# A change to a kernel

A Trainium2 kernel in Tile. Each change is traced through the code before it is run; then its result is given, and at the end why.

## The inputs

From the reference program:

~~~python
D_MODEL = 1024
BATCH = 1
SEQ = 1024
DEPTH = 2
GRID_W = 64
CTX_LEN = 256
EPS = 1e-6
N_BRANCH = 4
BRANCH_W = D_MODEL // 4
MLA_HEADS = 4
MLA_NOPE = 64
MLA_ROPE = 32
MLA_V = 64
MLA_QK = MLA_NOPE + MLA_ROPE
Q_LORA = 256
KV_LORA = 128
ROPE_THETA = 10000.0
Q_BLOCK = 128
S5_GROUP = 16
S5_GROUPS = BRANCH_W // S5_GROUP
S5_STATE = 64
LRU_BLOCKS = 4
LRU_BLOCK_W = BRANCH_W // LRU_BLOCKS
LRU_CONV = 4
LRU_C = 8.0
POOL_WINDOWS = (2, 4, 8, 16)
POOL_GROUP_W = BRANCH_W // len(POOL_WINDOWS)
OFF_KROPE = KV_LORA
OFF_S5 = OFF_KROPE + MLA_ROPE
OFF_LRU = OFF_S5 + BRANCH_W
OFF_CQ = OFF_LRU + BRANCH_W
OFF_POOL = OFF_CQ + Q_LORA
OFF_GATE = OFF_POOL + BRANCH_W
OFF_MERGE = OFF_GATE + N_BRANCH * BRANCH_W
IN_W = OFF_MERGE + N_BRANCH * D_MODEL
IN_SPLITS = (OFF_KROPE, OFF_S5, OFF_LRU, OFF_CQ, OFF_POOL, OFF_GATE, OFF_MERGE)
MEM_W = OFF_CQ
MEM_SPLITS = (OFF_KROPE, OFF_S5, OFF_LRU)
kernel_name = 'hybrid_mla_s5_rglru_pool_diffusion_block'
~~~

The reference program's inputs, by name, type and shape:

~~~text
x: float32 [1, 1024, 1024]
c: float32 [1, 1024]
ctx: float32 [1, 256, 1024]
c_ctx: float32 [1024]
w_ada: float32 [2, 1024, 3072]
b_ada: float32 [2, 3072]
norm_g: float32 [2, 1024]
w_in: float32 [2, 1024, 6304]
mla_q_norm: float32 [2, 256]
mla_kv_norm: float32 [2, 128]
mla_w_uq: float32 [2, 256, 384]
mla_w_ukv: float32 [2, 128, 512]
mla_q_gain: float32 [2, 96]
mla_k_gain: float32 [2, 96]
s5_a_re: float32 [2, 2, 16, 64]
s5_a_im: float32 [2, 2, 16, 64]
s5_log_dt: float32 [2, 2, 16]
s5_b_re: float32 [2, 2, 16, 64, 16]
s5_b_im: float32 [2, 2, 16, 64, 16]
s5_c_re: float32 [2, 2, 16, 16, 64]
s5_c_im: float32 [2, 2, 16, 16, 64]
s5_d: float32 [2, 256]
s5_w_glu: float32 [2, 256, 256]
lru_conv_w: float32 [2, 4, 256]
lru_conv_b: float32 [2, 256]
lru_lambda: float32 [2, 2, 256]
lru_w_a: float32 [2, 2, 4, 64, 64]
lru_b_a: float32 [2, 2, 256]
lru_w_x: float32 [2, 2, 4, 64, 64]
lru_b_x: float32 [2, 2, 256]
pool_w: float32 [2, 4, 64, 64]
pool_b: float32 [2, 256]
pool_scale: float32 [2, 256]
w_branch: float32 [2, 4, 256, 1024]
w_out: float32 [2, 1024, 1024]
~~~

## The kernel

This version passes the check below. Parts that the changes do not touch are left out, as marked.

~~~python
import math
from contextlib import ExitStack
from itertools import chain
import numpy as np
import concourse.bass as bass
import concourse.tile as tile
from concourse import mybir
F32 = mybir.dt.float32
F32R = mybir.dt.float32r
I32 = mybir.dt.int32
AF = mybir.ActivationFunctionType
ALU = mybir.AluOpType
AX = mybir.AxisListType
PSUM = bass.MemoryType.PSUM
DRAM = bass.MemoryType.DRAM
D = 1024
NK = 8
NCTX = 256
NLAT = 1024
NT = NCTX + NLAT
DEPTH = 2
EPS = 1e-6
HEADS = 4
QSCALE = 96.0 ** -0.5
CH = [(0, 256), (256, 512), (768, 512)]
SC = 192
MLA, S5B, LRUB, POOLB = 0, 1, 2, 3
ORDER = [POOLB, LRUB, MLA, S5B]
BSCALE = {MLA: 0.25, S5B: 0.0625, LRUB: 0.25, POOLB: 0.25}
V_BADA, V_G, V_QN, V_KVN, V_QG, V_KG, V_KRG = 0, 24, 32, 34, 35, 37, 38
V_D, V_CW, V_CB, V_LAM, V_BA, V_BX, V_PB, V_PS = 39, 41, 49, 51, 55, 59, 63, 65
NV = 67
def view(ap, *dims):
    total = int(np.prod(dims))
    ap = ap[:, 0:total]
    if len(dims) == 1:
        return ap
    names = "abcd"[:len(dims)]
    return ap.rearrange(f"p ({' '.join(names)}) -> p {' '.join(names)}", **dict(zip(names, dims)))
def bc(ap, shape):
    return ap.to_broadcast(shape)
def col3(ap):
    return ap.rearrange("p (a b) -> p a b", b=1)
class Net:
    def __init__(self, nc, tc, I, out, ctx):
        self.nc, self.tc, self.I, self.out = nc, tc, I, out
        self.uid = 0
        pool = lambda name, bufs, **kw: ctx.enter_context(tc.tile_pool(name=name, bufs=bufs, **kw))
        self.pk = pool("keep", 1)
        self.wraw, self.whl = pool("wraw", 2), pool("whl", 4)
        self.stream, self.chain = pool("stream", 3), pool("chain", 2)
        self.psg, self.pss, self.psm, self.psp = (
            pool(n, b, space=PSUM) for n, b in (("psg", 2), ("pss", 3), ("psm", 2), ("psp", 1)))
        self.dp = pool("dram", 1, space=DRAM)
    def name(self, s):
        self.uid += 1
        return f"{s}{self.uid}"
    def phase(self, name):
        return self.tc.tile_pool(name=self.name(name), bufs=1, reuse_waits="tile")
    def t(self, pool, tag, n, bufs=None, dt=F32):
        kw = {} if bufs is None else {"bufs": bufs}
        return pool.tile([128, n], dt, tag=tag, name=self.name(tag), **kw)
    def st(self, n=512):
        return self.stream.tile([128, 512], F32, tag="st", name=self.name("st"))[:, 0:n]
    def sc(self, n=512):
        return self.chain.tile([128, 512], F32, tag="sc", name=self.name("sc"))[:, 0:n]
    def ps(self):
        return self.psm.tile([128, 512], F32, tag="m", name=self.name("pm"))
    def pg(self):
        return self.psg.tile([128, 512], F32, tag="g", name=self.name("pg"))
    def pS(self):
        return self.pss.tile([128, 512], F32, tag="s", name=self.name("pS"))
    def pP(self):
        return self.psp.tile([128, 512], F32, tag="p", name=self.name("pP"))
    def dram(self, shape, nm):
        return self.dp.tile(list(shape), F32, name=self.name(nm))
    def dma(self, out, in_):
        self.nc.sync.dma_start(out=out, in_=in_)
    def hp(self, off=6000):
        return self.tc.high_priority(offset=off)
    def tt(self, out, a, b, op, eng=None):
        (eng or self.nc.vector).tensor_tensor(out=out, in0=a, in1=b, op=op)
    def stt(self, out, a, s, b, op0, op1):
        self.nc.vector.scalar_tensor_tensor(out=out, in0=a, scalar=s, in1=b, op0=op0, op1=op1)
    def ts(self, out, a, s1, s2, op0, op1, eng=None):
        kw = {} if op1 is None else {"op1": op1}
        (eng or self.nc.vector).tensor_scalar(out=out, in0=a, scalar1=s1, scalar2=s2, op0=op0, **kw)
    def act(self, out, a, func, bias=None, scale=1.0, accum=None):
        kw = {}
        if bias is not None:
            kw["bias"] = bias
        if accum is not None:
            kw["accum_out"] = accum
        self.nc.scalar.activation(out=out, in_=a, func=func, scale=scale, **kw)
    def mm(self, out, lhsT, rhs, start=True, stop=True):
        self.nc.tensor.matmul(out=out, lhsT=lhsT, rhs=rhs, start=start, stop=stop)
    def tr(self, out, in_, ident):
        self.nc.tensor.transpose(out=out, in_=in_, identity=ident)
    def rsqrt(self, y, v, t):
        self.ts(y.bitcast(I32), v.bitcast(I32), -0.5, 1597463007.0, ALU.mult, ALU.add)
        for _ in range(3):
            self.tt(t, y, y, ALU.mult)
            self.stt(t, t, -0.5, v, ALU.mult, ALU.mult)
            self.stt(y, t, 1.5, y, ALU.add, ALU.mult)
    def split(self, hi, lo, src, eng=None):
        self.act(hi, src, AF.Copy)
        self.tt(lo, src, hi.bitcast(F32), ALU.subtract, eng)
    def gain_split(self, hi, lo, src, gain):
        self.act(hi, src, AF.Identity, scale=gain)
        self.stt(lo, src, gain, hi.bitcast(F32), ALU.mult, ALU.subtract)
    def load_w(self, src, nk, small=False):
        m = src.shape[1] // nk
        out = []
        with self.hp():
            for i in range(0, nk * m, 512):
                n = min(512, nk * m - i)
                raw = self.wraw.tile([128, 512], F32, tag="wr", name=self.name("wr"))
                th, tl, w, kw = ("wph", "wpl", 256, {"bufs": 2}) if small else ("wh", "wl", 512, {})
                hi = self.whl.tile([128, w], F32R, tag=th, name=self.name(th), **kw)
                lo = self.whl.tile([128, w], F32R, tag=tl, name=self.name(tl), **kw)
                self.dma(raw[:, 0:n], src[:, i:i + n])
                self.split(hi[:, 0:n], lo[:, 0:n], raw[:, 0:n])
                out += [(hi[:, c:c + m], lo[:, c:c + m]) for c in range(0, n, m)]
        return out
    def gemm(self, ps, w, xh, xl):
        n, last = 0, len(w) * 3 - 1
        for k, (hi, lo) in enumerate(w):
            for a, b in ((lo, xh), (hi, xl), (hi, xh)):
                self.mm(ps, a, b(k), n == 0, n == last)
                n += 1
    def hgemm(self, w, ci, m=128, ps=None):
        s0, n = CH[ci]
        ps = self.pg() if ps is None else ps
        self.gemm(ps[0:m, 0:n], w, lambda k: self.Hh[:, k, s0:s0 + n], lambda k: self.Hl[:, k, s0:s0 + n])
        return ps[0:m, 0:n]
    def prologue(self):
        nc, I = self.nc, self.I
# ... lines 138 to 153 left out
        ms(k[32:64, 6:7], 0.0)
        self.ones, self.halfpi, self.halves, self.sgn = k[:, 0:1], k[:, 1:2], k[:, 2:4], k[:, 4:5]
        self.qmask = [k[:, 5:6], k[:, 6:7]]
        self.vec = []
        for l in range(DEPTH):
            a = self.t(pk, f"vec{l}", NV)
            self.dma(a, I["vec"][l])
            self.vec.append(a)
        self.mod = [view(self.t(pk, f"mod{l}", 48), 24, 2) for l in range(DEPTH)]
        cv, t = self.t(pk, "cv", 16), self.sc(16)
        self.dma(cv, I["cvec"])
        self.act(t, cv, AF.Tanh, scale=0.5)
        self.stt(cv, t, 1.0, cv, ALU.add, ALU.mult)
        ch = view(self.t(pk, "chl", 32, dt=F32R), 8, 4)
        self.split(ch[:, :, 0:2], ch[:, :, 2:4], view(cv, 8, 2))
        self.cact = ch
    def ada(self, l, c, bank):
        pt = bank()
        for k in range(NK):
            with self.hp():
                raw = self.wraw.tile([128, 512], F32, tag="wr", name=self.name("wa"))
                hi = self.whl.tile([128, 512], F32R, tag="wh", name=self.name("wah"))
                lo = self.whl.tile([128, 512], F32R, tag="wl", name=self.name("wal"))
                self.dma(raw, self.I["w_ada"][l, c, k])
                self.split(hi, lo, raw)
            for i, w in enumerate((lo, hi)):
                self.mm(pt[0:4], self.cact[:, k], w, k == 0 and i == 0, k == NK - 1 and i == 1)
            yield
        row = self.st()
        self.act(row[0:4], pt[0:4], AF.Copy)
        yield
        pq = bank()
        for i in range(4):
            self.tr(pq[:, 4 * i:4 * i + 4], row[0:4, 128 * i:128 * i + 128], self.ident[0:4, 0:4])
        self.ada_end(l, 4 * c, 4, pq)
        yield
    def ada_first(self, i, pool):
        for c in (i // 2, 2 + i // 2):
            cols = slice(256 * (i % 2), 256 * (i % 2) + 256)
            bank = self.pP()
            pt, pq = bank[0:4, 0:256], bank[:, 256:264]
            for k in range(0, NK, 2):
                raw, hi, lo = self.t(pool, "wa", 512, 8), self.t(pool, "wah", 512, 4, F32R), self.t(pool, "wal", 512, 4, F32R)
                self.dma(view(raw, 2, 256), self.I["w_ada"][0, c, k:k + 2].rearrange("k p n -> p k n")[:, :, cols])
                self.split(hi, lo, raw, self.nc.gpsimd if i > 0 and k < 4 else None)
                for d in range(2):
                    for w in (lo, hi):
                        self.mm(pt, self.cact[:, k + d], w[:, 256 * d:256 * d + 256], k + d == 0 and w is lo, k + d == NK - 1 and w is hi)
            row = self.st()
            self.act(row[0:4, 0:256], pt, AF.Copy)
            for t in range(2):
                self.tr(pq[:, 4 * t:4 * t + 4], row[0:4, 128 * t:128 * t + 128], self.ident[0:4, 0:4])
            self.ada_end(0, 4 * c + 2 * (i % 2), 2, pq)
    def ada_end(self, l, f, n, pq):
        col = lambda v: bc(col3(self.vec[l][:, v:v + n]), [128, n, 2])
        mo = self.mod[l][:, f:f + n]
        pq = view(pq, n, 4)
        self.stt(mo, pq[:, :, 0:2], 0.5, col(V_BADA + f), ALU.mult, ALU.add)
        self.stt(mo, pq[:, :, 2:4], 0.5, mo, ALU.mult, ALU.add)
        if 8 <= f < 16:
            self.stt(mo, mo, 1.0, col(V_G + f - 8), ALU.add, ALU.mult)
    def stats(self, ci, parts, pool, R):
        s0, n = CH[ci]
        nt = n // 128
        pt = self.ps()
        for t in range(nt):
            for i, p in enumerate(parts):
                self.mm(pt[:, t:t + 1], p[:, t * 128:(t + 1) * 128], self.ones, i == 0, i == len(parts) - 1)
        sm = self.t(pool, "nsm", 12, 3)
        v, y, w = sm[:, 0:nt], sm[:, 4:4 + nt], sm[:, 8:8 + nt]
        self.ts(v, pt[:, 0:nt], 1.0 / D, EPS, ALU.mult, ALU.add)
        self.rsqrt(y, v, w)
        yield
        rv = view(self.t(pool, "rv", 512), nt, 128)
        self.nc.vector.tensor_copy(out=rv, in_=bc(col3(y), [128, nt, 128]))
        pr = self.ps()
        for t in range(nt):
            self.tr(pr[:, t * 128:(t + 1) * 128], rv[:, t], self.ident)
        self.act(R[:, s0:s0 + n], pr[:, 0:n], AF.Copy)
        yield
    def build_h(self, l, ci, x, R, ks):
        s0, n = CH[ci]
        who = 1 if ci == 0 else 0
        for k in ks:
            tmp = self.st(n)
            A = self.mod[l][:, 8 + k, who:who + 1]
            B = self.mod[l][:, k, who:who + 1]
            hi = self.Hh[:, k, s0:s0 + n]
            self.stt(tmp, x[:, k], A, R[:, s0:s0 + n], ALU.mult, ALU.mult)
            self.act(hi, tmp, AF.Identity, bias=B)
            self.stt(self.Hl[:, k, s0:s0 + n], tmp, B, hi.bitcast(F32), ALU.add, ALU.subtract)
    def tok_sums(self, out, parts, ones):
        pt = self.pP()
        nt = parts[0].shape[1] // 128
        c = ones.shape[1]
        for t in range(nt):
            for i, p in enumerate(parts):
                self.mm(pt[:, t * c:(t + 1) * c], p[:, t * 128:(t + 1) * 128], ones, i == 0, i == len(parts) - 1)
        src = pt[:, 0:nt * c]
        if c > 1:
            src = src.rearrange("p (a b) -> p a b", b=c)
        self.nc.vector.tensor_copy(out=out, in_=src)
    def mla_in(self, l, pa):
        I, vec = self.I, self.vec[l]
        ckv = view(self.t(pa, "lat", 2 * NT, dt=F32R), 2, NT)
        kz = view(self.t(pa, "lat2", 2 * NT), 2, NT)
        m = {"sums": view(self.t(pa, "sums", 30), 3, 10), "ckv": ckv, "krT": kz[:, 0], "zg": kz[:, 1], "rope": self.t(pa, "rope", NT)}
        self.dma(m["rope"], I["rope"])
        sv = m["sums"]
        bank = iter([self.pg, self.pg, self.pS, self.pS, self.pS, self.ps])
        ws = [self.load_w(w, NK) for w in (I["w_in"][l, 0], I["w_kr"][l])]
        for part, ci in [(0, 1), (1, 1), (0, 0), (1, 0), (0, 2), (1, 2)] if l > 0 else [(p, ci) for p in range(2) for ci in (1, 2, 0)]:
            s0, n = CH[ci]
            cols = slice(s0, s0 + n)
            ps = self.hgemm(ws[part], ci, 64 if part else 128, next(bank)())
            sq = self.sc(n)
            with self.hp():
                if part == 0:
                    self.gain_split(ckv[:, 0, cols], ckv[:, 1, cols], ps, vec[:, V_KVN:V_KVN + 1])
                    self.act(sq, ps, AF.Square)
                else:
                    self.stt(m["krT"][0:64, cols], ps, vec[0:64, V_KRG:V_KRG + 1], m["rope"][0:64, cols], ALU.mult, ALU.mult)
                    self.act(sq[0:32], ps[0:32], AF.Square)
            rows = 32 if part else 128
            self.tok_sums(sv[:, part, s0 // 128:(s0 + n) // 128], [sq[0:rows]], self.ones[0:rows])
        return m
    def mla_kv(self, l, m, pa):
        nc, I, vec = self.nc, self.I, self.vec[l]
        sv, ckv, krT, zg = m["sums"], m["ckv"], m["krT"], m["zg"]
        sel = self.t(pa, "sel", 128)
        (knh, knl), (wvh, wvl) = self.load_w(I["w_ukv"][l], 2)
        self.dma(sel[0:64], I["sel"])
        st = self.t(pa, "mst", 192)
        rkv, r2, tmp = st[:, 0:10], st[:, 10:20], st[:, 20:30]
        zk, rkh = (st[:, a:a + 40].rearrange("p (t h) -> p t h", h=4) for a in (32, 72))
        z2r = st[:, 112:192].rearrange("p (t h r) -> p t h r", h=4, r=2)
# ... lines 290 to 294 left out
        for s0, n in CH:
            ps = self.pS()[:, 0:n]
            self.mm(ps, sel[0:64], krT[0:64, s0:s0 + n])
            self.act(rb[:, s0:s0 + n], ps, AF.Copy)
        for pr in range(2):
            for s0, n in CH:
                ps = self.pS()[:, 0:n]
                wp = slice(pr * 128, pr * 128 + 128)
                self.gemm(ps, [(knh[:, wp], knl[:, wp])], lambda k: ckv[:, 0, s0:s0 + n], lambda k: ckv[:, 1, s0:s0 + n])
                sq = self.sc(n)
                self.act(sq, ps, AF.Square)
                self.act(zg[:, s0:s0 + n], ps, AF.Identity, scale=vec[:, V_KG:V_KG + 1])
                self.tok_sums(zk[:, s0 // 128:(s0 + n) // 128, 2 * pr:2 * pr + 2], [sq], self.halves)
            z2, rk2 = (a[:, :, 2 * pr:2 * pr + 2] for a in (zk, rkh))
            sn2 = z2r[:, :, 2 * pr, :]
# ... lines 310 to 317 left out
            for a in range(2):
                h = 2 * pr + a
                no, ro = (slice(0, 64), slice(64, 128)) if a == 0 else (slice(64, 128), slice(0, 64))
                for s0, n in CH:
                    nt, t0 = n // 128, s0 // 128
                    kb = view(self.t(pa, "kb", 512, 2), nt, 2, 64)
                    src = z2r[:, t0:t0 + nt, h].rearrange("p t (r c) -> p t r c", c=1)
                    self.act(kb, bc(src, [128, nt, 2, 64]), AF.Copy)
                    ps = self.pS()
                    for t in range(nt):
                        self.tr(ps[:, t * 128:(t + 1) * 128], kb[:, t].rearrange("p a b -> p (a b)"), self.ident)
                    o = self.sc(n)
# ... lines 330 to 341 left out
    def cq_in(self, l, m, lat, pa):
# ... lines 343 to 345 left out
        for f in range(2):
            w = self.load_w(self.I["w_in"][l, 1 + f], NK)
            for ci in lat:
                s0, n = CH[ci]
                ps = self.hgemm(w, ci)
                sq = self.sc(n)
                with self.hp():
                    self.gain_split(m["cq"][0][:, f, s0:s0 + n], m["cq"][1][:, f, s0:s0 + n], ps, vec[:, V_QN + f:V_QN + f + 1])
                    self.act(sq, ps, AF.Square)
                self.tok_sums(cqs[:, f, s0 // 128:(s0 + n) // 128], [sq], self.ones)
        t0 = CH[lat[0]][0] // 128
        self.tt(sv[:, 2, t0:], cqs[:, 0, t0:], cqs[:, 1, t0:], ALU.add)
    def mla_q(self, l, m, lat, pa):
        I, vec, sv, (cqh, cql), rope = self.I, self.vec[l], m["sums"], m["cq"], m["rope"]
# ... lines 360 to 363 left out
        for h in range(HEADS):
# ... lines 365 to 369 left out
            for ci in lat:
                s0, n = CH[ci]
                ps = self.pS()[:, 0:n]
                self.gemm(ps, w[a::2], lambda f: cqh[:, f, s0:s0 + n], lambda f: cql[:, f, s0:s0 + n])
                sq, q = self.sc(n), self.sc(n)
                self.act(sq, ps, AF.Square)
                self.act(q[no], ps[no], AF.Identity, scale=qg[no])
                self.stt(q[ro], ps[ro], qg[ro], rope[ro, s0:s0 + n], ALU.mult, ALU.mult)
                self.tok_sums(qv[:, 0, s0 // 128:(s0 + n) // 128, h:h + 1].rearrange("p a b -> p (a b)"), [sq], self.qmask[a])
                self.dma(m["qD"][h][:, s0:s0 + n], q)
        z, y, w = qv[:, 0, t0:], qv[:, 1, t0:], qv[:, 2, t0:]
        nt = 10 - t0
        self.ts(tmp[:, t0:], sv[:, 2, t0:], EPS / 256, EPS * EPS, ALU.mult, ALU.add)
        self.ts(z, z, 1.0 / 96, None, ALU.mult, None)
        self.tt(z, z, bc(col3(tmp[:, t0:]), [128, nt, 4]), ALU.add)
        self.rsqrt(y, z, w)
        self.ts(z, y, QSCALE, None, ALU.mult, None)
        m["scale"] = qv[:, 0]
    def attention(self, m, lat, oD, pt_):
        nc = self.nc
        scale = m["scale"]
        for h in range(HEADS):
# ... lines 392 to 400 left out
            for q0 in starts:
# ... lines 402 to 407 left out
                for b in range(2):
                    P, sm = self.t(pt_, "P", NT, 4), self.t(pt_, "sm", 12, 4)
                    Ps.append(P)
                    cs = list(range(0, nk, 512))
                    mx3, su3 = sm[:, 0:len(cs)], sm[:, 4:4 + len(cs)]
                    mx, nb, su, rs = sm[:, 3:4], sm[:, 8:9], sm[:, 9:10], sm[:, 10:11]
                    Ss = []
                    for i, c0 in enumerate(cs):
                        n = min(512, nk - c0)
                        S = self.pS()[:, 0:n]
                        Ss.append(S)
                        for j, (a, k) in enumerate(((1, 0), (0, 1), (0, 0))):
                            self.mm(S, qt[:, a, b * 128:(b + 1) * 128], kt[:, k, c0:c0 + n], j == 0, j == 2)
                        nc.vector.tensor_reduce(out=mx3[:, i:i + 1], in_=S, axis=AX.X, op=ALU.max)
                    nc.vector.tensor_reduce(out=mx, in_=mx3, axis=AX.X, op=ALU.max)
                    sc = scale[:, q0 // 128 + b, h:h + 1]
                    self.ts(nb, mx, sc, -1.0, ALU.mult, ALU.mult)
                    for i, c0 in enumerate(cs):
                        n = min(512, nk - c0)
                        self.act(P[:, c0:c0 + n], Ss[i], AF.Exp, bias=nb, scale=sc, accum=su3[:, i:i + 1])
# ... lines 428 to 432 left out
                for kp in range(npair):
                    T = self.ps()
                    for i in range(2):
                        for b in range(2):
                            c = (2 * kp + i) * 128
                            self.tr(T[:, (2 * i + b) * 128:(2 * i + b + 1) * 128], Ps[b][:, c:c + 128], self.ident)
                    pt = view(self.t(pt_, "pt", 1024, 3, F32R), 2, 512)
                    self.split(pt[:, 0], pt[:, 1], T)
                    for i in range(2):
                        k = 2 * kp + i
                        for j in range(2):
                            self.mm(po[:, 0:256], vt[:, k], pt[:, j, i * 256:(i + 1) * 256], k == 0 and j == 0, k == 2 * npair - 1 and j == 1)
                for b in range(2):
                    self.tr(po[0:64, 256 + 128 * b:384 + 128 * b], rn[:, b], self.ident)
# ... lines 447 to 451 left out
    def lru_in(self, l, pa):
        vec, out = self.vec[l], []
        segs = [(0, 256, 0), (256, 1024, 259)]
        for f in range(2):
            w = self.load_w(self.I["w_in"][l, 3 + f], NK)
            xp = self.t(pa, "xp", 1312, 2)
            for c in (0, 258, 259, 1285):
# ... lines 459 to 466 left out
            for s0, n, p0 in segs:
# ... lines 468 to 470 left out
                for k in range(1, 4):
                    self.stt(o, xp[:, p0 + k:p0 + k + n], cw(k), o, ALU.mult, ALU.add)
            out.append(xl)
        return out
    def lru(self, l, xls, oD, outs, pa, pr):
        nc, I, vec = self.nc, self.I, self.vec[l]
        sp = self.t(pa, "lsp", 36)
        lam = vec[:, V_LAM:V_LAM + 4]
        e, z, z2, acc, p4, m4 = (sp[:, 4 * i:4 * i + 4] for i in range(6))
        hba = sp[:, 24:32]
        self.stt(e, lam, -1.0, lam, ALU.mult, ALU.max)
# ... lines 482 to 485 left out
        self.tt(z2, z, z, ALU.mult)
        nc.vector.memset(acc, 1.0 / 17)
        for d in (15, 13, 11, 9, 7, 5, 3, 1):
            self.tt(acc, acc, z2, ALU.mult)
            self.ts(acc, acc, 1.0 / d, None, ALU.add, None)
        self.tt(acc, acc, z, ALU.mult)
        self.ts(z2, lam, -1.0, 0.0, ALU.mult, ALU.max)
        self.stt(acc, acc, 2.0, z2, ALU.mult, ALU.add)
        self.ts(p4, acc, 4.0, None, ALU.mult, None)
        self.ts(m4, acc, -4.0, None, ALU.mult, None)
        self.ts(hba, vec[:, V_BA:V_BA + 8], 0.5, None, ALU.mult, None)
        wg = self.t(pa, "wg", 1024)
        self.dma(wg, I["w_lru"][l])
        wgv = view(wg, 2, 2, 2, 128)
        for f in range(2):
            xl = xls[f]
            y = self.t(pr, "ly", NT)
            for d in range(2):
# ... lines 504 to 506 left out
                for s0, n in CH:
                    for g, dst in ((0, tr), (1, ti)):
                        ps = self.ps()[:, 0:n]
                        self.mm(ps, wgv[:, d, g, f], xl[:, s0:s0 + n])
                        self.act(dst[:, s0:s0 + n], ps, AF.Tanh, bias=hba[:, 4 * g + c:4 * g + c + 1], scale=0.5)
                self.act(a, tr, AF.Exp, bias=col(m4), scale=col(m4))
                self.act(th, tr, AF.Tanh, bias=col(p4), scale=col(p4))
                self.act(tr, a, AF.Square)
                self.stt(th, tr, 1.0, th, ALU.add, ALU.mult)
                self.act(th, th, AF.Sqrt, scale=0.25)
# ... lines 517 to 529 left out
    def pool_in(self, l, lat, pa):
        out = []
        for f in range(2):
            w = self.load_w(self.I["w_in"][l, 5 + f], NK)
            xp = self.t(pa, "xp", 1312, 2)
            for c, n in ((0, 8), (264, 16), (1304, 8)):
                self.nc.gpsimd.memset(xp[:, c:c + n], 0.0)
            for ci in lat:
# ... lines 538 to 540 left out
                with self.hp():
                    self.act(xp[:, off:off + n], ps, AF.Copy)
            out.append(xp)
        return out
    def pool(self, l, xps, oD, lat, pa, pr):
        nc, I, vec = self.nc, self.I, self.vec[l]
# ... lines 547 to 551 left out
        segs = [(0, 256, 8)] if 0 in lat else []
        segs.append((256, 1024, 280))
        W = 1312
        b = 0 if 0 in lat else 272
        g = nc.gpsimd
        for f in range(2):
# ... lines 558 to 579 left out
            for ci in lat:
                s0, n = CH[ci]
                ps = self.ps()[:, 0:n]
                self.mm(ps, wp[:, f * 128:(f + 1) * 128], p[:, s0:s0 + n])
                o = p[:, s0:s0 + n]
                self.act(o, ps, AF.Identity, scale=vec[:, V_PS + f:V_PS + f + 1], bias=bs[:, f:f + 1])
                self.dma(oD[f][:, s0:s0 + n], o)
    def s5_in(self, l, pr):
        uF, uD = self.dram((256, 8, SC), "uF"), self.dram((16, 8, 16, SC), "uD")
        for f in range(2):
            w = self.load_w(self.I["w_in"][l, 7 + f], NK)
            sv = view(self.t(pr, f"l{3 + f}", 8 * SC), 8, SC)
            for ci in range(3):
# ... lines 593 to 600 left out
            for g in range(8):
                self.dma(uD[8 * f + g].rearrange("s i c -> i s c"), sv[16 * g:16 * g + 16])
        return uF, uD
    def cmul(self, o_re, o_im, a_re, a_im, b_re, b_im, t1, t2, eng=None):
        self.tt(t1, a_re, b_re, ALU.mult, eng)
        self.tt(t2, a_im, b_im, ALU.mult, eng)
        self.tt(o_re, t1, t2, ALU.subtract, eng)
        self.tt(t1, a_re, b_im, ALU.mult, eng)
        self.tt(t2, a_im, b_re, ALU.mult, eng)
        self.tt(o_im, t1, t2, ALU.add, eng)
    def s5_head(self, l, p5):
        nc, I = self.nc, self.I
# ... lines 613 to 616 left out
        are, aim, ldt, dt, mag, th, r, t1, t2, sn, cs, abr, abi, u_r, u_i, den, x1 = (sm[:, 16 * i:16 * i + 16] for i in range(17))
# ... lines 618 to 664 left out
        F_, B_ = slice(0, 64), slice(64, 128)
        for i, src in enumerate((pr, pi)):
            v.tensor_copy(out=ao[F_, i], in_=src[F_, :, 0:8][:, :, ::-1])
            v.tensor_copy(out=ao[B_, i], in_=src[B_, :, 0:8])
# ... lines 669 to 679 left out
        for (w_r, w_i), last in (((un[:, 0, :, 0:17], un[:, 1, :, 0:17]), 16), ((un[:, 0, :, 17:29], un[:, 1, :, 17:29]), 11)):
# ... lines 681 to 685 left out
            for k in (1, 2, 4, 8):
                c = min(k, last - k)
                q1, q2 = (tp[:, 128 * i:128 * i + 16 * c].rearrange("p (g t) -> p g t", t=c) for i in range(2))
                self.cmul(w_r[:, :, k + 1:k + 1 + c], w_i[:, :, k + 1:k + 1 + c], w_r[:, :, 1:c + 1], w_i[:, :, 1:c + 1],
                          bc(w_r[:, :, k:k + 1], [128, 16, c]), bc(w_i[:, :, k:k + 1], [128, 16, c]), q1, q2)
        return {"ao": ao, "un": un, "fr": fr, "fi": fi, "rho": rho}
    def s5(self, l, uF, uD, oD, lat, p5):
        nc, I = self.nc, self.I
# ... lines 694 to 697 left out
        F_, B_ = slice(0, 64), slice(64, 128)
        ctx_out = 0 in lat
        c0 = 0 if ctx_out else 32
        G = 2
        n = G * SC
        mats = I["s5p"][l][:, 48:1072].rearrange("p (k g i) -> p k g i", k=4, g=16)
        for q in range(16 // G):
# ... lines 705 to 725 left out
            wcv = view(wc, 2, G, 16, 8).rearrange("p k g i t -> p k g t i")
            for i, (x, y, z, w_, op, dst) in enumerate(((0, bbr, 1, bbi, ALU.subtract, rqr), (0, bbi, 1, bbr, ALU.add, rqi))):
                self.tt(m1, e4(x), b4(y), ALU.mult, g)
                self.tt(m2, e4(z), b4(w_), ALU.mult)
# ... lines 730 to 737 left out
            self.tt(wcv[:, 1], m2, m1, ALU.subtract)
            pt = self.pS()
            for gg in range(G):
                for k in range(2):
                    self.tr(view(pt, G, 2, 128)[:, gg, k], ev[:, k, gg].rearrange("p t i -> p (t i)"), self.ident)
            self.act(wb, pt, AF.Copy)
            pt = self.pS()
            pv = view(pt, 2, G, 16)
            for gg in range(G):
                for w_ in range(2):
                    for i, (src, c_) in enumerate(((rqr, cre), (rqi, nci))):
                        self.mm(pv[:, w_, gg], src[:, gg, 8 * w_:8 * w_ + 8].rearrange("p t i -> p (t i)"), c_[:, gg], i == 0, i == 1)
            gt = self.t(p5, "y12", 64)
            self.act(gt, pt[:, 0:64], AF.Copy)
            gD = self.dram((256, 32), "s5g")
            self.dma(gD.rearrange("(w p) c -> p w c", w=2), view(gt, 2, 32))
# ... lines 754 to 774 left out
            for gg in range(G):
                ps = view(self.pS(), 2, SC)
                for k in range(2):
                    self.mm(ps[:, k], wbv[:, gg, k], u[:, gg])
                self.act(xv[:, :, gg], ps, AF.Copy)
            m1, m2 = view(tm, 2, G, SC)[:, 0], view(tm, 2, G, SC)[:, 1]
# ... lines 781 to 788 left out
            for k in range(2):
                for gg in range(G):
# ... lines 791 to 793 left out
                    v.tensor_tensor_scan(out=b[B_][:, ::-1], data0=decay[B_], data1=a[B_][:, ::-1], initial=0.0,
                                         op0=ALU.mult, op1=ALU.add)
            for k, op in enumerate((ALU.add, ALU.subtract)):
                self.tt(m1, xv[:, k], dr, ALU.mult)
                self.tt(m2, xv[:, 1 - k], di, ALU.mult, g)
# ... lines 799 to 808 left out
            for gg in range(G):
                ps = self.pS()[:, c0:160]
                self.mm(ps, wkv[:, gg], u[:, gg, c0:160], True, False)
                self.mm(ps, wcm[:, 0, gg], rv[:, 0, gg, c0:160], False, False)
                self.mm(ps, wcm[:, 1, gg], rv[:, 1, gg, c0:160], False, True)
                self.act(yo[:, gg, c0:160], ps, AF.Copy)
            self.dma(yD[gs].rearrange("g p c -> p g c")[:, :, c0:160], yo[:, :, c0:160])
            yield
        yield from self.s5_out(l, uF, yD, oD, lat, p5)
    def s5_out(self, l, uF, yD, oD, lat, p5):
# ... lines 819 to 822 left out
        for ci in lat:
# ... lines 824 to 826 left out
            for f in range(2):
# ... lines 828 to 832 left out
                self.stt(o.rearrange("p (c s) -> p s c", s=8), uv, vec[:, V_D + f:V_D + f + 1], yv[:, ::-1], ALU.mult, ALU.add)
                self.act(t, o, AF.Square)
                self.ts(t, t, 0.044715, 1.0, ALU.mult, ALU.add)
                self.tt(t, t, o, ALU.mult)
# ... lines 837 to 840 left out
            for f in range(2):
                ps = self.pS()[:, 0:n]
                for k in range(2):
                    self.mm(ps, wg[:, k, f * 128:(f + 1) * 128], gv[:, k], k == 0, k == 1)
                t = self.sc(n)
                self.act(t, ps, AF.Tanh, scale=0.25)
                self.stt(t, t, 1.0, gv[:, f], ALU.add, ALU.mult)
                self.dma(oD[f][:, s0:s0 + n], t)
    def gate(self, l, b, f, lat, gD):
        w = self.load_w(self.I["w_in"][l, 9 + 2 * b + f], NK)
        for ci in lat:
            s0, n = CH[ci]
            ps = self.hgemm(w, ci)
            t = self.st(n)
            with self.hp():
                self.act(t, ps, AF.Tanh, scale=0.5)
                self.stt(t, t, 1.0, ps, ALU.add, ALU.mult)
                self.dma(gD[f][:, s0:s0 + n], t)
    def logits(self, l, b, j, lat, tD, bg):
        w = self.load_w(self.I["w_in"][l, 17 + 8 * b + j], NK)
        for ci in lat:
            s0, n = CH[ci]
            ps = self.hgemm(w, ci)
            t = self.st(n)
            with self.hp():
                self.act(t, ps, AF.Tanh, scale=0.5)
                self.dma(tD[j][:, s0:s0 + n], t)
            next(bg, None)
    def merge(self, l, lat, oD, gD, tD, pc, s5):
        nc, I = self.nc, self.I
        y = [self.t(pc, f"y{j}", NT) for j in range(NK)]
        bv = view(self.t(pc, "b", 4 * NT, 1, F32R), 4, NT)
        bh, bl = bv[:, 0:2], bv[:, 2:4]
        ada = chain.from_iterable(self.ada(*a, self.pP) for a in ([(0, 4), (0, 5)] + [(1, c) for c in range(6)] if l == 0 else []))
        for bi, b in enumerate(ORDER):
# ... lines 876 to 878 left out
            for ci in lat:
                s0, n = CH[ci]
                for f in range(2):
                    with self.hp(2000):
                        o, gt = (self.stream.tile([128, 512], F32, tag="og", name=self.name("og"), bufs=2)[:, 0:n] for _ in range(2))
# ... lines 884 to 886 left out
                        self.split(bh[:, f, s0:s0 + n], bl[:, f, s0:s0 + n], o)
            for j in range(NK):
                if bi > 0:
                    w = self.load_w(I["w_in"][l, 17 + 8 * b + j], NK)
                else:
                    a0 = CH[lat[0]][0]
                    self.dma(y[j][:, a0:], tD[j][:, a0:])
                wp = self.load_w(I["w_branch"][l, b, j], 2, True)
                for ci in lat if j < NK - 1 else [1] + [c for c in lat if c != 1]:
                    s0, n = CH[ci]
                    if bi > 0:
# ... lines 898 to 910 left out
                    if bi > 0:
                        next(ada, None)
                        next(s5, None)
                    if b == S5B and ci == 2:
                        next(ada, None)
                        next(ada, None)
        for _ in ada:
            pass
        with self.hp():
            for ci in [1] + [c for c in lat if c != 1]:
                s0, n = CH[ci]
                for k in range(NK):
                    self.split(self.Hh[:, k, s0:s0 + n], self.Hl[:, k, s0:s0 + n], y[k][:, s0:s0 + n])
    def next_h(self, l, xs, acc, pd):
        R = self.t(pd, "R", NT)
        for cis in ((1, 0), (2,)):
            st = [self.stats(ci, [acc[ci]], pd, R) for ci in cis]
            for _ in range(2):
                for g in st:
                    next(g)
                yield
            for ci in cis:
                for k in range(0, NK, 4):
                    self.build_h(l, ci, xs[ci], R, range(k, k + 4))
                    yield
            yield None
    def out_proj(self, l, groups, xsrc, pd, xs, acc, bg):
        last = l == DEPTH - 1
        for grp in groups:
            if not last:
                for ci in grp:
                    n = CH[ci][1]
                    xs[ci], acc[ci] = view(self.t(pd, f"x{ci}", 8 * n), 8, n), self.t(pd, f"acc{ci}", n)
            for j in range(NK):
                w = self.load_w(self.I["w_out"][l, j], NK)
                for ci in grp:
                    s0, n = CH[ci]
                    c = 1 if ci == 0 else 0
                    with self.hp(2000):
                        x0 = self.stream.tile([128, 512], F32, tag="og", name=self.name("ox"), bufs=2)[:, 0:n]
                        self.dma(x0, xsrc[:, j, s0:s0 + n])
                    ps = self.hgemm(w, ci)
                    x = x0 if last else xs[ci][:, j]
                    with self.hp():
                        self.stt(x, ps, self.mod[l][:, 16 + j, c:c + 1], x0, ALU.mult, ALU.add)
                        if last:
                            self.dma(self.out[:, j, s0 - NCTX:s0 - NCTX + n], x)
                        elif j == 0:
                            self.act(acc[ci], x, AF.Square)
                        else:
                            sq = self.sc(n)
                            self.act(sq, x, AF.Square)
                            self.tt(acc[ci], acc[ci], sq, ALU.add, self.nc.gpsimd)
                if grp is groups[-1] and 0 < j < NK - 1:
                    next(bg, None)
            if not last:
                for ci in grp:
                    s0, n = CH[ci]
                    if ci > 0:
                        self.dma(self.x1D[:, :, s0:s0 + n], xs[ci])
    def layer(self, l):
        tc = self.tc
        lat = [0, 1, 2] if l < DEPTH - 1 else [1, 2]
        oD = {b: self.dram((2, 128, NT), "oD") for b in ORDER}
        gD = {b: self.dram((2, 128, NT), "gD") for b in ORDER}
        with self.phase("pr") as pr, self.phase("pa") as pa:
            m = self.mla_in(l, pa)
            self.mla_kv(l, m, pa)
            uF, uD = self.s5_in(l, pr)
            xl = self.lru_in(l, pa)
            self.lru(l, xl, oD[LRUB], lat, pa, pr)
            self.cq_in(l, m, lat, pa)
            self.mla_q(l, m, lat, pa)
            xp = self.pool_in(l, lat, pa)
            gates = ((b, f) for b in ORDER for f in range(2))
            for _ in self.pool(l, xp, oD[POOLB], lat, pa, pr):
                b, f = next(gates)
                self.gate(l, b, f, lat, gD[b])
        with self.phase("p5") as p5:
            with self.phase("pt") as pt_:
                self.attention(m, lat, oD[MLA], pt_)
            for b, f in gates:
                self.gate(l, b, f, lat, gD[b])
            s5 = self.s5(l, uF, uD, oD[S5B], lat, p5)
            tD = self.dram((NK, 128, NT), "tD")
            for j in range(NK):
                self.logits(l, ORDER[0], j, lat, tD, s5)
            with self.phase("pc") as pc:
                self.merge(l, lat, oD, gD, tD, pc, s5)
    def run(self):
        I = self.I
        self.prologue()
        self.x1D = self.dram((128, 8, NT), "x1")
        pd_ = self.phase("pd")
        pd = pd_.__enter__()
        xs = {}
        with self.tc.tile_pool(name="wa", bufs=1, reuse_waits="tile") as wa:
            self.ada_first(0, wa)
            for ci in (1, 2, 0):
                s0, n = CH[ci]
                xs[ci] = view(self.t(pd, f"x{ci}", 8 * n), 8, n)
                for k in (0, 4):
                    self.dma(xs[ci][:, k:k + 4], I["xT"][:, k:k + 4, s0:s0 + n])
            R = self.t(pd, "R", NT)
            for ci in (1, 2, 0):
                n = CH[ci][1]
                a = self.t(pd, "acc", 512, 2)[:, 0:n]
                for k in range(NK):
                    sq = a if k == 0 else self.t(pd, "sq", 512, 2)[:, 0:n]
                    self.act(sq, xs[ci][:, k], AF.Square)
                    if k > 0:
                        self.tt(a, a, sq, ALU.add)
                for _ in self.stats(ci, [a], pd, R):
                    pass
                if ci:
                    self.ada_first(ci, wa)
            for ci in (1, 2, 0):
                self.build_h(0, ci, xs[ci], R, (0, 1))
            for i in range(1, 4):
                if i > 2:
                    self.ada_first(i, wa)
                for ci in (1, 2, 0):
                    self.build_h(0, ci, xs[ci], R, (2 * i, 2 * i + 1))
        for l in range(DEPTH):
            if l > 0:
                for _ in h:
                    pass
            pd_.__exit__(None, None, None)
            self.layer(l)
            pd_ = self.phase("pd")
            pd = pd_.__enter__()
            if l < DEPTH - 1:
                xs, acc = {}, {}
                h = self.next_h(l + 1, xs, acc, pd)
                self.out_proj(l, [[1, 0], [2]], I["xT"] if l == 0 else self.x1D, pd, xs, acc, h)
            else:
                self.out_proj(l, [[1], [2]], I["xT"] if l == 0 else self.x1D, pd, {}, {}, iter(()))
        pd_.__exit__(None, None, None)
def mixer_kernel(nc, tc, I, out):
    with ExitStack() as ctx:
        Net(nc, tc, I, out, ctx).run()
def _rope_table():
    t = np.arange(NLAT)
    inv = (np.float32(10000.0) ** (-np.arange(8, dtype=np.float32) / np.float32(8))).astype(np.float32)
    row = (t // 64).astype(np.float32)[:, None] * inv
    col = (t % 64).astype(np.float32)[:, None] * inv
    out = np.ones((64, NT), np.float32)
    out[32:64, :NCTX] = 0.0
    for i, ang in ((0, row), (16, col)):
        c, s = np.cos(ang).T, np.sin(ang).T
        out[i:8 + i, NCTX:] = c
        out[8 + i:16 + i, NCTX:] = c
        out[32 + i:40 + i, NCTX:] = -s
        out[40 + i:48 + i, NCTX:] = s
    return np.concatenate([out, out], 0)
_PARTNER = np.array([i + 8 if i % 16 < 8 else i - 8 for i in range(32)])
def _edge_table():
    out = np.zeros((128, 66), np.float32)
    e = out[:, :64].reshape(128, 2, 4, 8)
    for f in range(2):
        for half in range(2):
            w = (2, 4, 8, 16)[2 * f + half]
            rows = slice(64 * half, 64 * half + 64)
            out[rows, 64 + f] = 1.0 / w
            for si, n in enumerate((NCTX, NLAT)):
                t = np.arange(n)
                cnt = np.clip(t + w // 2, 0, n) - np.clip(t - w // 2, 0, n)
                e[rows, f, 2 * si] = 1.0 / cnt[:8]
                e[rows, f, 2 * si + 1] = 1.0 / cnt[-8:]
    return out
def _kt(w):
    k, m = w.shape
    return w.reshape(k // 128, 128, m).transpose(1, 0, 2).reshape(128, -1)
def _cols(w):
    k, m = w.shape
    return w.reshape(k // 128, 128, m // 128, 128).transpose(2, 1, 0, 3).reshape(m // 128, 128, k)
def _fv(v):
    return v.reshape(-1, 128).T
def _blockdiag(w):
    out = np.zeros((128, 128), np.float32)
    out[:64, :64] = w[0]
    out[64:, 64:] = w[1]
    return out
def _layout(a):
    L = {}
# ... lines 1096 to 1108 left out
    for l in range(DEPTH):
        wi = a["w_in"][l]
        ckv, kr, s5, lru, cq, pool = (wi[:, s:s + n] for s, n in
                                      ((0, 128), (128, 32), (160, 256), (416, 256), (672, 256), (928, 256)))
        out["w_in"].append(_cols(np.concatenate([ckv, cq, lru, pool, s5, wi[:, 1184:]], 1)))
        out["w_kr"].append(_kt(np.concatenate([kr, kr[:, _PARTNER]], 1)))
        out["w_ada"].append(a["w_ada"][l].reshape(8, 128, 6, 512).transpose(2, 0, 1, 3))
        qg, kg = a["mla_q_gain"][l], a["mla_k_gain"][l]
        qr = [qg[64:], qg[64:][_PARTNER]]
        qg = np.stack([np.concatenate([qg[:64]] + qr), np.concatenate(qr + [qg[:64]])], 1)
        kgn = np.concatenate([kg[:64], kg[:64]])
        krg = np.concatenate([kg[64:], kg[64:][_PARTNER], np.ones(64, np.float32)])
        two = lambda w: np.concatenate([_fv(w[0]), _fv(w[1])], 1)
        out["vec"].append(np.concatenate(
            [_fv(a["b_ada"][l]), _fv(a["norm_g"][l]), _fv(a["mla_q_norm"][l]), _fv(a["mla_kv_norm"][l]),
             qg, kgn[:, None], krg[:, None], _fv(a["s5_d"][l]),
# ... lines 1125 to 1127 left out
        ukv = a["mla_w_ukv"][l].reshape(128, 4, 128)
        out["w_ukv"].append(np.concatenate([ukv[:, :, :64].reshape(128, 256), ukv[:, :, 64:].reshape(128, 256)], 1))
        uq = a["mla_w_uq"][l].reshape(256, 4, 96)
        no, ro = uq[:, :, :64], np.concatenate([uq[:, :, 64:], uq[:, :, 64:][:, :, _PARTNER]], 2)
        uq = np.stack([np.concatenate([no, ro][::1 - 2 * (h % 2)], 2)[:, h] for h in range(4)], 1)
        out["w_uq"].append(uq.reshape(2, 128, 2, 256).transpose(2, 1, 0, 3).reshape(2, 128, 512))
        out["w_lru"].append(np.concatenate(
            [_blockdiag(a[n][l, d, 2 * f:2 * f + 2]) for d in range(2) for n in ("lru_w_a", "lru_w_x") for f in range(2)], 1))
        out["w_pool"].append(np.concatenate([_blockdiag(a["pool_w"][l, 2 * f:2 * f + 2]) for f in range(2)], 1))
        out["w_glu"].append(_kt(a["s5_w_glu"][l]))
        out["w_branch"].append(np.stack([_cols(a["w_branch"][l, b]) for b in range(4)]))
        out["w_out"].append(_cols(a["w_out"][l]))
        dp = lambda w: w.transpose(0, 2, 1).reshape(128, 16)
        mats = [dp(a["s5_a_re"][l]), dp(a["s5_a_im"][l]), np.repeat(a["s5_log_dt"][l], 64, 0).reshape(2, 64, 16).reshape(128, 16)]
        for n in ("s5_b_re", "s5_b_im"):
            mats.append(a[n][l].transpose(0, 2, 1, 3).reshape(128, 256))
        for n in ("s5_c_re", "s5_c_im"):
            mats.append(a[n][l].transpose(0, 3, 1, 2).reshape(128, 256))
        out["s5p"].append(np.concatenate(mats, 1))
    for k, v in out.items():
        L[k] = np.stack(v)
    return {k: np.ascontiguousarray(v, dtype=np.float32) for k, v in L.items()}
def kernel(**inputs):
    import concourse.bacc as bacc
    from concourse.bass_utils import run_bass_kernel_spmd
    arrays = _layout({k: np.asarray(v) for k, v in inputs.items()})
    nc = bacc.Bacc("TRN2", target_bir_lowering=False, num_devices=1)
    I = {k: nc.dram_tensor(f"in_{k}", v.shape, mybir.dt.from_np(v.dtype), kind="ExternalInput").ap() for k, v in arrays.items()}
    out = nc.dram_tensor("out_y", (128, 8, NLAT), F32, kind="ExternalOutput").ap()
    with tile.TileContext(nc) as tc:
        mixer_kernel(nc, tc, I, out)
    r = run_bass_kernel_spmd(nc, [{f"in_{k}": v for k, v in arrays.items()}], core_ids=[0])
    y = np.asarray(r.results[0]["out_y"])
    return np.ascontiguousarray(y.transpose(1, 0, 2).reshape(D, NLAT).T)[None]
~~~

## The check

Each version is built for the chip and then run in the instruction-level simulator with its race detector on. The run must end, and the outputs must be finite and agree with the reference within bounds. A version can fail by a data race, a semaphore race, a deadlock, NaN or inf, wrong values, a read of memory that it has not written, or a refusal by the build. The simulator fills memory that was never written with NaN and refuses most reads of bytes that still belong to an earlier tile. Tile gives a tile its slot at its first write; tiles of one tag take their slots in the order in which the code first writes them, while other ready work may be reordered; a deadlock over slots is found when the kernel is built.

## Change 1, to the kernel above

~~~diff
--- before.py
+++ after.py
@@ -1014,21 +1014,16 @@
             R = self.t(pd, "R", NT)
             for ci in (1, 2, 0):
                 n = CH[ci][1]
-                a = self.t(pd, "acc", 512, 2)[:, 0:n]
+                parts = []
                 for k in range(NK):
-                    sq = a if k == 0 else self.t(pd, "sq", 512, 2)[:, 0:n]
+                    sq = self.t(pd, "sq", 512, 4)[:, 0:n]
                     self.act(sq, xs[ci][:, k], AF.Square)
-                    if k > 0:
-                        self.tt(a, a, sq, ALU.add)
-                for _ in self.stats(ci, [a], pd, R):
+                    parts.append(sq)
+                for _ in self.stats(ci, parts, pd, R):
                     pass
-                if ci:
-                    self.ada_first(ci, wa)
-            for ci in (1, 2, 0):
                 self.build_h(0, ci, xs[ci], R, (0, 1))
             for i in range(1, 4):
-                if i > 2:
-                    self.ada_first(i, wa)
+                self.ada_first(i, wa)
                 for ci in (1, 2, 0):
                     self.build_h(0, ci, xs[ci], R, (2 * i, 2 * i + 1))
         for l in range(DEPTH):
~~~

### Trace

1. The diff, hunk by hunk, all of it in `run`.
 - `a` (pool `pd`, tag `acc`, 2 buffers) goes away and a list `parts` comes in.
 - `sq` is now allocated for every k, tag `sq`, from 2 buffers to 4.
 - The `self.tt(a, a, sq, ALU.add)` on VectorE is removed. Each `sq` is appended to `parts` instead.
 - `stats` receives eight tiles instead of one. It writes PSUM tag `m` (pool `psm`, 2 banks), `nsm`, `rv` and `R`.
 - `if ci: self.ada_first(ci, wa)` is removed, and so is the second loop header over ci. `build_h(0, ci, xs[ci], R, (0, 1))` therefore runs right after each chunk's `stats`.
 - `if i > 2` is removed, so `ada_first(i, wa)` runs for i = 1, 2, 3 ahead of each pair of k.

2. Space. Before: `acc` 2 x 512 x 4 B = 4096 B and `sq` 2 x 2048 B = 4096 B per partition. After: `sq` 4 x 2048 B = 8192 B. The total is the same, 8192 B. Nothing to refuse here.

3. Moved work: does `build_h` read `self.mod[0]` columns before they are written? `build_h` for (0, 1) reads columns 8, 9 and 0, 1. `ada_first(0, wa)` runs before the loop, with c in (0, 2) and i % 2 = 0, and calls `ada_end(0, 4 * c + 2 * (i % 2), 2, pq)` at f = 0 and f = 8, two columns each. That gives 0, 1 and 8, 9.
 For i = 1, c is again (0, 2): f = 2 and 10, which supplies k = 2, 3. For i = 2, c is (1, 3): f = 4 and 12, for k = 4, 5. For i = 3: f = 6 and 14, for k = 6, 7. Each call precedes its `build_h`. The columns are covered.

4. Moved work: `R`. `build_h` reads `R[:, s0:s0 + n]` of its own chunk. The last statement of `stats` for that chunk, `self.act(R[:, s0:s0 + n], pr[:, 0:n], AF.Copy)`, is traced just before it, because the `for _ in self.stats(...)` loop exhausts the generator. The Tile dependency on `R` then orders the read.

5. Operand legality of the new matmuls. `p[:, t * 128:(t + 1) * 128]` is an F32 SBUF slice [128, 128] and `self.ones` is [128, 1]; these are the shapes and dtypes that the single part had. For ci = 0, n = 256, so t runs over 0 and 1 and both slices lie inside the 256 written columns. Legal.

6. Lifetimes of `sq`. The first trip is ci = 1: n = 512, nt = 4. The code writes eight tiles of tag `sq`, k = 0..7, call them q0..q7. Four slots exist. q0..q3 take slots 0..3 at their first write, `self.act(sq, xs[ci][:, k], AF.Square)`. q4 needs one slot back.
 A slot comes back when a tile's every accessor is done. The accessors of q0 are its ACT write and the matmuls in `stats`:
 `for t in range(nt):` / `for i, p in enumerate(parts):` / `self.mm(pt[:, t:t + 1], p[:, t * 128:(t + 1) * 128], self.ones, i == 0, i == len(parts) - 1)`.
 So q0 is read at (t, i) = (0, 0), (1, 0), (2, 0) and (3, 0). Its last read is the 25th of 32 matmuls.

7. Running the 32 matmuls by hand in their written order. (0, 0) to (0, 3) read q0..q3 and can run once ACT has squared those. (0, 4) reads q4, columns 0..127. q4 has no slot until one of q0..q3 is released. The earliest release is q0 after (3, 0), which comes after (0, 4), then (1, 0) to (1, 7), then (2, 0) to (2, 7). So (0, 4) waits on ACT's write of q4, that write waits on (3, 0), and (3, 0) stands behind (0, 4). This is a cycle.

8. Could the cycle be broken by reordering: (1, 0), (2, 0), (3, 0) ahead of (0, 4)? Their operand q0 is ready early, and other ready work may be moved. All 32 matmuls write columns 0..3 of one PSUM tile, `pt = self.ps()`, hence one bank and the same four quadrants. Tile keeps two TensorE instructions on one bank in queue order, which holds (1, 0) behind (0, 7).
 The Trainium skill's PSUM page says a matmul that opens a group clears the written-bits of the whole 2 KiB bank over the quadrants it writes. If (1, 0) with `start` moved between (0, 3) and (0, 4), then (0, 4) would find its bit clear and overwrite column 0, losing four of eight partial sums. A reordering would thus break the deadlock only by giving wrong statistics. No order of these instructions both ends and is right with four slots.

9. Does anything else free an `sq` slot? The old code had a consumer per k: `self.tt(a, a, sq, ALU.add)` read each `sq` once, and two slots were then enough. That line is gone and nothing else reads `sq`. For ci = 0, nt = 2, and q0's last read is (1, 0), the 9th matmul, still behind (0, 4), so the short chunk has the same cycle. The first chunk met is ci = 1.

10. Other slots, briefly. `psm` has two banks and `stats` holds `pt`, then `pr`; unchanged. `ada_first` uses tags `wa`, `wah`, `wal` and bank `pP` in the same way, moved later. The GpSimd split for `i > 0 and k < 4` is kept for i = 1, 2, 3, with SBUF operands only. Parts of `prologue` are not printed, but `self.ones` is set there in a printed line.

11. Weighing. The moved `ada_first` and `build_h` calls, the space and the shapes hold. The eight live `sq` tiles against four slots do not: `stats` needs q4 at the fifth matmul, while q0 is free only after the 25th. This is met in the very first `stats` call of the kernel and follows from the written order, not from timing. The slot scheduler should find no ready instruction and report the deadlock at build. On a chip, groups interleaved as in step 8 would give wrong values. The forecast is a deadlock over the slots of tag `sq`.

Verdict before the run: it deadlocks (chance of passing: 3 in 100).

### Result

The version deadlocked.

~~~text
DeadlockException: Deadlock detected!
Tile wr316_1458 (needed by I-1461, InstDMACopy from kernel.py::78) is waiting for a slot of tag 'wr' of pool 'wraw' (bufs=2); all of that tag's slots are held by wr306_1357, wr309_1363.
Tile wh307_1358 (needed by I-1361, InstActivation from kernel.py::94) is waiting for a slot of tag 'wh' of pool 'whl' (bufs=4); all of that tag's slots are held by wh204_816, wh207_822, wh210_828, wh232_1038.
Tile sq49_232 (needed by I-233, InstActivation from kernel.py::94) is waiting for a slot of tag 'sq' of pool 'pd12' (bufs=4); all of that tag's slots are held by sq45_224, sq46_226, sq47_228, sq48_230.
Tile pP101_484 (needed by I-491, InstMatmult from kernel.py::96) is waiting for a slot of tag 'p' of pool 'psp' (bufs=1); all of that tag's slots are held by pP87_437.
Tile wah123_558 (needed by I-561, InstActivation from kernel.py::94) is waiting for a slot of tag 'wah' of pool 'wa' (bufs=4); all of that tag's slots are held by wah103_486, wah106_496, wah109_506, wah112_516.
Tile wa156_676 (needed by I-679, InstDMACopy from kernel.py::78) is waiting for a slot of tag 'wa' of pool 'wa' (bufs=8); all of that tag's slots are held by wa122_557, wa125_567, wa128_577, wa131_587, wa136_604, wa139_614, wa142_624, wa145_634.
If the tiles on a line above must be live at the same time, raise bufs= for their tag or give some of them another tag.
  line 1152, in kernel: with tile.TileContext(nc) as tc:
~~~

## Trying a fix

Step 7 found this fault. The message's line on tag `sq` of pool `pd12` (bufs=4) shows it: `sq49_232` is q4, and the holders `sq45_224`, `sq46_226`, `sq47_228`, `sq48_230` are q0 to q3. One repair is to supply eight slots within the space already used.

~~~diff
--- before.py
+++ after.py
@@ -194,5 +194,5 @@
             pt, pq = bank[0:4, 0:256], bank[:, 256:264]
             for k in range(0, NK, 2):
-                raw, hi, lo = self.t(pool, "wa", 512, 8), self.t(pool, "wah", 512, 4, F32R), self.t(pool, "wal", 512, 4, F32R)
+                raw, hi, lo = self.t(pool, "wa", 512, 4), self.t(pool, "wah", 512, 4, F32R), self.t(pool, "wal", 512, 4, F32R)
                 self.dma(view(raw, 2, 256), self.I["w_ada"][0, c, k:k + 2].rearrange("k p n -> p k n")[:, :, cols])
                 self.split(hi, lo, raw, self.nc.gpsimd if i > 0 and k < 4 else None)
@@ -1017,5 +1017,5 @@
                 parts = []
                 for k in range(NK):
-                    sq = self.t(pd, "sq", 512, 4)[:, 0:n]
+                    sq = self.t(pd, "sq", 512, 8)[:, 0:n]
                     self.act(sq, xs[ci][:, k], AF.Square)
                     parts.append(sq)
~~~

All eight squares of a chunk now hold slots, so every matmul of `stats` can run and release them for the next chunk. `sq` grows by 8192 B per partition; four fewer `wa` buffers give 8192 B back, so the total stays that of the passing kernel. Each `wa` tile is released after its `split`, so four cannot close a cycle. What remains is a fault in the moved calls that the deadlock hid; their columns were traced and hold. Chance of passing: 90 in 100.

The patched version passed the check.

The run confirms that eight `sq` slots end the deadlock and that the moved `ada_first` and `build_h` calls pass, though not on a chip. The patch cures the fault for the check. It gives up four of eight `wa` buffers, so fewer `w_ada` loads can be ahead of their `split`. Both hunks ran together, so the need for the `wa` cut is not proven. The loops in `stats`, with one `start` per bank, are another place to mend.

## Why change 1 failed

The rule comes from the code and the message: a slot frees only when its tile's every accessor is done, so a tag needs as many slots as tiles that stay live together. The lines on the other tags are likely knock-on waits. Before change 1 the same matmul line was safe, because VectorE had summed the squares into the one part `a` and each `sq` was released after its add.

On a chip. The build stops while the instructions are being ordered, so no program exists and nothing reaches a chip.

The trace in hindsight. The forecast was right. Steps 6 and 7 decided it, and both hold: their recount gives 3 x 8 + 1 = 25 for (3, 0), and step 9's figure for ci = 0, (1, 0) as the 9th matmul, holds too. Step 8's wrong-values alternative was not run; the patched version keeps the written order of the matmuls and their `start` flags, and so does not test it. The patched version keeps the moved `ada_first` and `build_h` calls of steps 3 and 4, which settles those doubts for the check. Step 2's space total also holds for the patched version, once `wa` is counted with `sq`. No deciding step rested on left-out lines; step 10 only noted that parts of `prologue` are not printed.

To carry over. When a running sum is replaced by a list of tiles accumulated in matmuls, compare the tag's slots with the tiles that must live until the outer loop's last pass. If the loops are swapped to shorten those lives, check that no matmul with `start` clears the written-bits of a sum still open in the same bank and quadrants; one `start`, on the first matmul into them, is one way.
